# Pre-normalised mixer operands through DRAM, and pooling and retention-block steps moved beside the mixer units

A Trainium2 kernel in Tile, reviewed for correctness before it was run.

## The reference

~~~python
import jax, jax.numpy as jnp
from jax import lax
import numpy as np
D_MODEL = 1024
BATCH = 1
SEQ = 1024
DEPTH = 1
N_RET_HEADS = 4
RET_QK_DIM = 128
RET_V_DIM = 2 * RET_QK_DIM
RET_QK_W = N_RET_HEADS * RET_QK_DIM
RET_V_W = N_RET_HEADS * RET_V_DIM
CHUNK = 128
ROPE_BASE = 10000.0
POOL_WINDOWS = (2, 4, 8, 16)
POOL_GROUPS = len(POOL_WINDOWS)
POOL_GROUP_DIM = 128
POOL_W = POOL_GROUPS * POOL_GROUP_DIM
D_FF = 4 * D_MODEL
IN_COLS = 2 * RET_QK_W + 2 * RET_V_W + POOL_W + 2 * D_MODEL
EPS = 1e-6
kernel_name = "hybrid_retention_pool_gated_block"
def rmsnorm(x, g):
    xf = x.astype(jnp.float32)
    y = xf * lax.rsqrt(jnp.mean(xf * xf, axis=-1, keepdims=True) + EPS)
    return (y * g.astype(jnp.float32)).astype(x.dtype)
def rotary(x, pos):
    half = x.shape[-1] // 2
    inv_freq = ROPE_BASE ** (-jnp.arange(half, dtype=jnp.float32) * 2.0 / x.shape[-1])
    ang = pos.astype(jnp.float32)[:, None] * inv_freq[None, :]
    cos = jnp.cos(ang)[None, :, None, :]
    sin = jnp.sin(ang)[None, :, None, :]
    x1, x2 = x[..., :half], x[..., half:]
    return jnp.concatenate([x1 * cos - x2 * sin, x1 * sin + x2 * cos], axis=-1)
def retention_chunkwise(q, k, v):
    B, S, H, dk = q.shape
    dv = v.shape[-1]
    N = S // CHUNK
    log_gamma = jnp.log(1.0 - jnp.exp2(-5.0 - jnp.arange(H, dtype=jnp.float32)))
    qc = q.reshape(B, N, CHUNK, H, dk)
    kc = k.reshape(B, N, CHUNK, H, dk)
    vc = v.reshape(B, N, CHUNK, H, dv)
    idx = jnp.arange(CHUNK, dtype=jnp.float32)
    diff = idx[:, None] - idx[None, :]
    inner_decay = jnp.where(diff[None] >= 0,
                            jnp.exp(log_gamma[:, None, None] * jnp.maximum(diff, 0.0)[None]), 0.0)
    scores = jnp.einsum('bnchd,bnmhd->bnhcm', qc, kc) * inner_decay[None, None]
    inner = jnp.einsum('bnhcm,bnmhe->bnche', scores, vc)
    zeta = jnp.exp(log_gamma[:, None] * (CHUNK - 1.0 - idx)[None, :])
    xi = jnp.exp(log_gamma[:, None] * (idx + 1.0)[None, :])
    chunk_kv = jnp.einsum('bnmhd,hm,bnmhe->nbhde', kc, zeta, vc)
    chunk_decay = jnp.exp(log_gamma * CHUNK)[None, :, None, None]
    def step(state, kv):
        return state * chunk_decay + kv, state
    init = jnp.zeros((B, H, dk, dv), jnp.float32)
    _, prev_states = lax.scan(step, init, chunk_kv)
    cross = jnp.einsum('bnchd,hc,nbhde->bnche', qc, xi, prev_states)
    return (inner + cross).reshape(B, S, H, dv)
def multiscale_pool(u, w_grp, scale):
    B, S, _ = u.shape
    uf = u.astype(jnp.float32)
    cs = jnp.cumsum(uf, axis=1)
    t = jnp.arange(S)
    outs = []
    for g, w in enumerate(POOL_WINDOWS):
        sl = slice(g * POOL_GROUP_DIM, (g + 1) * POOL_GROUP_DIM)
        csg = cs[..., sl]
        shifted = jnp.pad(csg, ((0, 0), (w, 0), (0, 0)))[:, :S]
        cnt = jnp.minimum(t + 1, w).astype(jnp.float32)[None, :, None]
        outs.append((csg - shifted) / cnt - uf[..., sl])
    p = jnp.stack(outs, axis=2)
    y = jnp.einsum('bsgc,gcd->bsgd', p, w_grp.astype(jnp.float32)).reshape(B, S, POOL_W)
    return (y * scale.astype(jnp.float32)).astype(u.dtype)
def hybrid_layer(x, ln_mix, w_in, b_gate, gn_gain, w_ret_up, pool_w, pool_scale,
                 w_pool_up, w_o, ln_mlp, w_up, w_down):
    B, S, D = x.shape
    h = rmsnorm(x, ln_mix)
    z = h @ w_in
    o = 0
    q = z[..., o:o + RET_QK_W]; o += RET_QK_W
    k = z[..., o:o + RET_QK_W]; o += RET_QK_W
    v = z[..., o:o + RET_V_W]; o += RET_V_W
    g = z[..., o:o + RET_V_W]; o += RET_V_W
    pu = z[..., o:o + POOL_W]; o += POOL_W
    gate_logits = z[..., o:o + 2 * D]
    pos = jnp.arange(S)
    qh = rotary(q.astype(jnp.float32).reshape(B, S, N_RET_HEADS, RET_QK_DIM), pos) * (RET_QK_DIM ** -0.5)
    kh = rotary(k.astype(jnp.float32).reshape(B, S, N_RET_HEADS, RET_QK_DIM), pos)
    vh = v.astype(jnp.float32).reshape(B, S, N_RET_HEADS, RET_V_DIM)
    ret = retention_chunkwise(qh, kh, vh)
    mu = jnp.mean(ret, axis=-1, keepdims=True)
    var = jnp.mean(jnp.square(ret - mu), axis=-1, keepdims=True)
    ret_n = ((ret - mu) * lax.rsqrt(var + EPS)).reshape(B, S, RET_V_W) * gn_gain.astype(jnp.float32)
    y_ret = (jax.nn.silu(g.astype(jnp.float32)) * ret_n).astype(x.dtype) @ w_ret_up
    y_pool = multiscale_pool(pu, pool_w, pool_scale) @ w_pool_up
    gates = jax.nn.sigmoid(gate_logits + b_gate)
    mixed = gates[..., :D] * y_ret + gates[..., D:] * y_pool
    x = x + mixed @ w_o
    h2 = rmsnorm(x, ln_mlp)
    x = x + jnp.square(jax.nn.relu(h2 @ w_up)) @ w_down
    return x
def setup_inputs(seed: int = 0) -> dict:
    key = jax.random.key(seed)
    ks = jax.random.split(key, 16)
    L = DEPTH
    f32 = jnp.float32
    def nrm(k, shape, fan_in):
        return jax.random.normal(k, shape, f32) * (fan_in ** -0.5)
    def gain(k, shape):
        return 1.0 + 0.02 * jax.random.normal(k, shape, f32)
    return {
        "x": jax.random.normal(ks[0], (BATCH, SEQ, D_MODEL), f32),
        "ln_mix": gain(ks[1], (L, D_MODEL)),
        "w_in": nrm(ks[2], (L, D_MODEL, IN_COLS), D_MODEL),
        "b_gate": 0.02 * jax.random.normal(ks[3], (L, 2 * D_MODEL), f32),
        "gn_gain": gain(ks[4], (L, RET_V_W)),
        "w_ret_up": nrm(ks[5], (L, RET_V_W, D_MODEL), RET_V_W),
        "pool_w": nrm(ks[6], (L, POOL_GROUPS, POOL_GROUP_DIM, POOL_GROUP_DIM), POOL_GROUP_DIM),
        "pool_scale": gain(ks[7], (L, POOL_W)),
        "w_pool_up": nrm(ks[8], (L, POOL_W, D_MODEL), POOL_W),
        "w_o": nrm(ks[9], (L, D_MODEL, D_MODEL), D_MODEL),
        "ln_mlp": gain(ks[10], (L, D_MODEL)),
        "w_up": nrm(ks[11], (L, D_MODEL, D_FF), D_MODEL),
        "w_down": nrm(ks[12], (L, D_FF, D_MODEL), D_FF),
        "ln_final": gain(ks[13], (D_MODEL,)),
    }
def reference(x, ln_mix, w_in, b_gate, gn_gain, w_ret_up, pool_w, pool_scale,
              w_pool_up, w_o, ln_mlp, w_up, w_down, ln_final):
    for l in range(DEPTH):
        x = hybrid_layer(x, ln_mix[l], w_in[l], b_gate[l], gn_gain[l], w_ret_up[l],
                         pool_w[l], pool_scale[l], w_pool_up[l], w_o[l], ln_mlp[l],
                         w_up[l], w_down[l])
    return rmsnorm(x, ln_final)
_drawn_inputs = setup_inputs
def setup_inputs(seed=0):
    import zlib
    import numpy as np
    out = dict(_drawn_inputs(seed))
    spreads = {}
    factors = {'ln_mix': 3.295,
     'b_gate': 8.0,
     'gn_gain': 30.74,
     'pool_scale': 23.947,
     'ln_mlp': 12.996,
     'ln_final': 7.477}
    for name, (base, spread) in spreads.items():
        noise = np.random.default_rng([zlib.crc32(name.encode()), seed]).standard_normal(out[name].shape)
        drawn = base * np.exp(spread * noise) if base else spread * noise
        out[name] = __import__('jax').numpy.asarray(drawn.astype(out[name].dtype))
    for name, factor in factors.items():
        out[name] = (out[name] * factor).astype(out[name].dtype)
    return out
~~~

## The kernel before

This version passed the check below.

Parts that the change does not touch are left out, as marked.

~~~python
from contextlib import ExitStack
import numpy as np
import concourse.bass as bass
import concourse.tile as tile
from concourse import mybir
from concourse._compat import with_exitstack
from concourse.masks import make_identity
F32 = mybir.dt.float32
F32R = mybir.dt.float32r
AF = mybir.ActivationFunctionType
ALU = mybir.AluOpType
PSUM = bass.MemoryType.PSUM
P = 128
D = 1024
S = 1024
KT = D // P
TT = S // P
HALF = 512
NH = 4
DK = 128
DV = 256
CH = 128
WINDOWS = (2, 4, 8, 16)
DFF = 4096
NF = DFF // P
NJ = NF // 2
NLAST = 4
BUILD = ((0,), (1, 2), (3,), ())
POOLED = 3
RET = (5, 6, 7, 8)
EPS = 1e-6
GAMMA = [1.0 - 2.0 ** (-5.0 - h) for h in range(NH)]
V_LNM, V_GNG, V_BG, V_PSC, V_LNL, V_LNF, V_N = 0, 8, 16, 32, 36, 44, 52
@with_exitstack
def block_kernel(ctx: ExitStack, tc: tile.TileContext, a: dict, out: bass.AP):
    nc = tc.nc
    ctx.enter_context(nc.allow_low_precision("float32 operands are carried as exact pairs"))
    consts = ctx.enter_context(tc.tile_pool(name="consts", bufs=1))
    apool = ctx.enter_context(tc.tile_pool(name="apool", bufs=1))
    wpool = ctx.enter_context(tc.tile_pool(name="wpool", bufs=4))
    rpool = ctx.enter_context(tc.tile_pool(name="rpool", bufs=2))
    stat = ctx.enter_context(tc.tile_pool(name="stat", bufs=2))
    pmm = ctx.enter_context(tc.tile_pool(name="pmm", bufs=5, space=PSUM))
    paux = ctx.enter_context(tc.tile_pool(name="paux", bufs=3, space=PSUM))
    nc.scalar.preload_act_table_set("sigmoid_and_others")
    idle = apool.tile([P, HALF], mybir.dt.bfloat16, tag="a", name="idle", bufs=9)
    nc.vector.memset(idle, 0.0)
    awake = pmm.tile([P, HALF], F32, tag="mm", name="awake")
    for i in range(12):
        nc.tensor.matmul(awake, idle[:, :P], idle, start=True, stop=True)
    ident = consts.tile([P, P], F32, name="ident")
    make_identity(nc, ident)
    ones = consts.tile([P, 2], F32, name="ones")
    nc.gpsimd.memset(ones, 1.0)
    nhalf = consts.tile([P, 4], F32, name="nhalf")
    nc.gpsimd.memset(nhalf, -0.5)
    vec = consts.tile([P, V_N], F32, name="vec")
    decays = consts.tile([P, 3, NH], F32, name="decays")
    mask = consts.tile([P, NH, CH], F32, name="mask")
    corr = consts.tile([P, 4, 16], F32, name="corr")
    BUFS = {"h": 16, "r": 16, "a": 9}
    def a_tile(tag, name, dtype=F32, shape=(P, S)):
        return apool.tile(list(shape), dtype, tag=tag, name=name, bufs=BUFS[tag])
    def pair_tile(tag, name):
        return a_tile(tag, name, F32R, (P, 2, HALF))
    def mm_bank(name):
        return pmm.tile([P, HALF], F32, tag="mm", name=name)
    def aux_bank(name):
        return paux.tile([P, HALF], F32, tag="aux", name=name)
    def w_tile(name, dtype=F32R):
        return wpool.tile([P, 2 * S], dtype, tag="w", name=name)
    def load_raw(src, name):
        raw = rpool.tile([P, S], F32, tag="raw", name=f"raw_{name}")
        nc.sync.dma_start(raw, src)
        return raw
    def split_weights(raw, hi, lo, on_vector=False):
        if on_vector:
            nc.vector.tensor_copy(hi, raw)
        else:
            nc.scalar.activation(hi, raw, AF.Copy)
        nc.vector.tensor_tensor(lo, raw, hi.bitcast(F32), ALU.subtract)
    def load_split(src, hi, lo, name):
        split_weights(load_raw(src, name), hi, lo)
    def load_piece(src, name, cols=P, raw=None, on_vector=False):
        w = w_tile(name)
        raw = raw if raw is not None else load_raw(src, name)
        split_weights(raw, w[:, :S], w[:, S:], on_vector)
        return w.rearrange("p (s k j) -> p s k j", s=2, j=cols)
    def load_wide(src, name, raws=None):
        whi, wlo = w_tile(name + "_hi"), w_tile(name + "_lo")
        for i in range(2):
            sl = slice(i * S, (i + 1) * S)
            raw = raws[i] if raws else load_raw(src[i], f"{name}_{i}")
            split_weights(raw, whi[:, sl], wlo[:, sl])
        return [w.rearrange("p (k j) -> p k j", j=256) for w in (whi, wlo)]
    PASSES = ((0, 0), (0, 1), (1, 0))
    def product(ps, nk, stationary, moving):
        n = nk * len(PASSES)
        i = 0
        for k in range(nk):
            for sa, sb in PASSES:
# ... lines 102 to 104 left out
                i += 1
    def feature_major(ps, w, x, half, nk=KT, j0=0):
        product(
            ps, nk,
            lambda k, s: w[:, s, k, j0 : j0 + P],
            lambda k, s: x[k][half][:, s, :],
        )
    def split_pair(dst, src):
        nc.scalar.activation(dst[:, 0, :], src, AF.Copy)
        nc.vector.tensor_tensor(dst[:, 1, :], src, dst[:, 0, :].bitcast(F32), ALU.subtract)
    def split_scaled(dst, ps, scale):
        nc.scalar.activation(dst[:, 0, :], ps, AF.Copy, scale=scale)
        nc.vector.scalar_tensor_tensor(
            dst[:, 1, :], ps, scale, dst[:, 0, :].bitcast(F32), ALU.mult, ALU.subtract
        )
    def rstd_of(ssq, name, n):
        tag = f"rstd_{name}" if name[0] == "a" else "rstd"
        rstd = stat.tile([P, n], F32, tag=tag, name=f"rstd_{name}")
        if name[0] == "z":
            nc.scalar.activation(rstd, ssq, AF.Copy, scale=1.0 / D, bias=EPS)
        else:
            nc.vector.tensor_scalar(rstd, ssq, 1.0 / D, EPS, ALU.mult, ALU.add)
        nc.gpsimd.tensor_tensor(rstd, rstd, nhalf[:, :n], ALU.pow)
        return rstd
    def spread(rstd, n, name):
# ... lines 130 to 135 left out
    def token_rstd(sums, name):
        n = sums[0].shape[1] // P
        ps = aux_bank(f"sums_{name}")
        for t in range(n):
            for i, part in enumerate(sums):
                nc.tensor.matmul(
                    ps[:, t : t + 1], part[:, t * P : (t + 1) * P], ones[:, :1],
# ... lines 143 to 145 left out
    dram = ctx.enter_context(tc.tile_pool(name="dram", bufs=1, space=bass.MemoryType.DRAM))
    def dram_tile(name, shape):
        return dram.tile(list(shape), F32, name=name)
    def pair_dram(name, n):
        return dram_tile(name, (n, P, 2, HALF))
    def store_pair(dst, t):
        nc.gpsimd.dma_start(dst, t.bitcast(F32))
    def load_pair(t, src):
        nc.sync.dma_start(t.bitcast(F32), src)
    B11, B21, B22, T1, T2, T3, T4 = range(7)
    def seven(name, src, moving, done, late=False, after=None):
        raw = w_tile(f"raw_{name}", F32)
        nc.sync.dma_start(raw, src)
        raw = raw.rearrange("p (b j) -> p b j", b=4)
        a11, a12, a22, a21 = (raw[:, i, :] for i in range(4))
        tmp = w_tile(f"tmp_{name}", F32).rearrange("p (b j) -> p b j", b=4)
        p1, u2, u4, s3 = (tmp[:, i, :] for i in range(4))
        s1, s2, s4 = a21, a11, a12
        ws = {}
        def stationary(x, src, *adds):
            for dst, u, v in adds:
                nc.vector.tensor_tensor(dst, u, v, ALU.add)
            ws[x] = pair_tile("a", f"w{x}_{name}")
            split_pair(ws[x], src)
        def mult(ps, x, ks=range(4), start=True):
            for k in ks:
                for n, (sa, sb) in enumerate(PASSES):
                    nc.tensor.matmul(
                        ps, ws[x][:, sa, k * P : (k + 1) * P], moving[x][k][:, sb, :],
# ... lines 175 to 177 left out
        X, Y = mm_bank(f"ps_X{name}"), aux_bank(f"ps_Y{name}")
        Z, V = mm_bank(f"ps_Z{name}"), mm_bank(f"ps_V{name}")
        groups = {
            B11: (X, (a11,)),
            T2: (Y, (s2, (s3, a11, a21), (s1, a21, a22), (s2, s1, a11))),
            T1: (Z, (s1,)),
            T3: (V, (s3,)),
        }
        rest = range(4)
        if late:
            rest = (3,)
            for x, (ps, made) in groups.items():
                stationary(x, *made)
                mult(ps, x, range(3))
        def opening(x):
            ps, made = groups[x]
            if not late:
                stationary(x, *made)
            mult(ps, x, rest)
        def closing(ps, x, *made):
            stationary(x, *made)
            mult(ps, x, start=False)
        opening(B11)
        nc.scalar.activation(p1, X, AF.Copy)
        opening(T2)
        nc.vector.tensor_tensor(u2, p1, Y, ALU.subtract)
        closing(X, B21, a12)
        done(0, 0, X)
        if after:
            after()
        opening(T1)
        nc.vector.tensor_tensor(u4, u2, Z, ALU.add)
        opening(T3)
        done(1, 1, V, u4)
        closing(Z, B22, s4, (s4, a12, s2))
        done(0, 1, Z, u2)
        closing(V, T4, a22)
        done(1, 0, V, u2)
    def moving_blocks(lo, hi, given=True):
        l0, l1 = lo[:, :HALF], lo[:, HALF:]
        h0, h1 = hi[:, :HALF], hi[:, HALF:]
        if given:
            yield B11, l0
        nc.vector.tensor_tensor(l0, l0, l1, ALU.subtract)
        yield T1, l0
        nc.vector.tensor_tensor(l1, h1, l1, ALU.subtract)
        yield T3, l1
        if given:
            yield B22, h1
        nc.vector.tensor_tensor(h1, h1, l0, ALU.add)
        yield T2, h1
        if given:
            yield B21, h0
        nc.vector.tensor_tensor(h0, h1, h0, ALU.subtract)
        yield T4, h0
    xT = a["xT"].rearrange("(k p) t -> p k t", p=P)
    hT = [[None, None] for _ in range(KT)]
    nc.scalar.dma_start(vec, a["vec"])
    raw_q = rpool.tile([P, S], F32, tag="raw", name="raw_w_qT0")
    xt = [[None] * (KT // 2) for _ in range(2)]
    def load_xT(half, pairs=range(KT // 2)):
        for kp in pairs:
            xt[half][kp] = a_tile("r", f"xT{half}_{kp}", shape=(P, 2, HALF))
            nc.sync.dma_start(
                xt[half][kp], xT[:, 2 * kp : 2 * kp + 2, half * HALF : (half + 1) * HALF]
            )
    xs = []
    def load_x(half):
        for t in range(4 * half, 4 * half + 4):
            xs.append(a_tile("r", f"x_{t}"))
            nc.sync.dma_start(xs[t], a["x"][t * P : (t + 1) * P, :])
    xt[0][0] = a_tile("r", "xT0_0", shape=(P, 2, HALF))
    nc.sync.dma_start(raw_q[:, :HALF], a["w_fm"][0][:, :HALF])
    nc.scalar.dma_start(xt[0][0][:, 0, :], xT[:, 0, :HALF])
    nc.sync.dma_start(xt[0][0][:, 1, :], xT[:, 1, :HALF])
    load_xT(0, (1,))
    nc.sync.dma_start(raw_q[:, HALF:], a["w_fm"][0][:, HALF:])
    raw_k = load_raw(a["w_fm"][4], "w_kT0")
    load_xT(0, (2, 3))
    load_xT(1)
    R1 = a_tile("a", "R1")
    load_x(0)
    cosT, sinT = a_tile("r", "cosT"), a_tile("r", "sinT")
    nc.sync.dma_start(cosT, a["cosT"])
    nc.sync.dma_start(sinT, a["sinT"])
    raw_q1 = load_raw(a["w_fm"][1], "w_qT1")
    load_x(1)
    raw_v = [load_raw(a["w_v"][0][0], "w_v0_0")]
    raw_v.append(load_raw(a["w_v"][0][1], "w_v0_1"))
    for t, name in ((mask, "mask"), (decays, "decays"), (corr, "corr")):
        nc.sync.dma_start(t, a[name])
    def gained_half(half, ks=range(KT)):
        for k in ks:
            hT[k][half] = pair_tile("h", f"hT{k}_{half}")
            split_scaled(
                hT[k][half], xt[half][k // 2][:, k % 2, :], vec[:, V_LNM + k : V_LNM + k + 1]
            )
    w_q = w_tile("w_qT0").rearrange("p (s n) -> p s n", s=2)
    for sl in (slice(0, HALF), slice(HALF, S)):
        split_weights(raw_q[:, sl], w_q[:, 0, sl], w_q[:, 1, sl], on_vector=True)
        if sl.start == 0:
            gained_half(0, range(4))
    w_first = {"qT0": w_q.rearrange("p s (k j) -> p s k j", j=P)}
    w_first["kT0"] = load_piece(None, "w_kT0", raw=raw_k)
    gained_half(0, range(4, KT))
    gained_half(1)
    w_first["qT1"] = load_piece(None, "w_qT1", raw=raw_q1)
    rstd1 = []
    for half in range(2):
        sl = slice(half * HALF, (half + 1) * HALF)
        ssq = stat.tile([P, 4], F32, tag="ssq", name=f"ssq_a{half}")
        for t in range(4):
            xh = xs[half * 4 + t]
            nc.scalar.activation(xh, xh, AF.Square, accum_out=ssq[:, t : t + 1])
        rstd1.append(rstd_of(ssq, f"a{half}", 4))
        nc.vector.tensor_copy(R1[:, sl], spread(rstd1[half], 4, f"a{half}"))
        nc.vector.tensor_tensor(cosT[:, sl], cosT[:, sl], R1[:, sl], ALU.mult)
        nc.vector.tensor_tensor(sinT[:, sl], sinT[:, sl], R1[:, sl], ALU.mult)
    def rotary(*wanted):
        ws, dsts = {}, {}
        for col, name in wanted:
            w = w_first.pop(name, None)
            ws[name] = w if w is not None else load_piece(a["w_fm"][col], f"w_{name}")
            dsts[name] = a_tile("r", name)
        order = [(name, half) for half in range(2) for _, name in wanted]
        for name, half in order:
            dst = dsts[name]
            sl = slice(half * HALF, (half + 1) * HALF)
            ps = mm_bank(f"ps_{name}_{half}")
            feature_major(ps, ws[name], hT, half)
            tmp = a_tile("r", f"rot_{name}_{half}", shape=(P, HALF))
            nc.vector.tensor_tensor(dst[:, sl], ps, cosT[:, sl], ALU.mult)
            nc.vector.tensor_tensor(tmp[64:, :], ps[:64, :], sinT[:64, sl], ALU.mult)
            nc.vector.tensor_tensor(tmp[:64, :], ps[64:, :], sinT[64:, sl], ALU.mult)
            nc.vector.tensor_tensor(dst[:, sl], dst[:, sl], tmp, ALU.add)
        return [dsts[name] for _, name in wanted]
    def values(h):
        w = load_wide(a["w_v"][h], f"w_v{h}", raw_v if h == 0 else None)
        v = []
        for pr in range(TT // 2):
# ... lines 318 to 320 left out
            for i in range(2):
                c0 = (pr % 2 * 2 + i) * P
                product(
                    ps[:, i * DV : (i + 1) * DV], KT,
                    lambda k, s: hT[k][half][:, s, c0 : c0 + P],
                    lambda k, s: w[s][:, k, :],
                )
            for i in range(2):
# ... lines 329 to 331 left out
                )
            v.append(vt)
        return v
    def exact(ps, lhs, rhs, start=True, stop=True):
        for n, (sa, sb) in enumerate(PASSES):
            nc.tensor.matmul(
                ps, lhs(sa), rhs(sb), start=start and n == 0, stop=stop and n == len(PASSES) - 1
            )
    retn_dram = dram_tile("retn_dram", (KT, P, S))
    def retain(h, qT, kT, v):
        kz, scm = [], []
        for half in range(2):
            ps = aux_bank(f"ps_kt{h}_{half}")
            for t in range(4):
                c = half * 4 + t
                nc.tensor.transpose(
                    ps[:, t * CH : (t + 1) * CH], kT[:, c * CH : (c + 1) * CH], ident
                )
            kz.append(pair_tile("r", f"kz{h}_{half}"))
            split_scaled(kz[half], ps, decays[:, 0, h : h + 1])
            ps = aux_bank(f"ps_s{h}_{half}")
            for t in range(4):
                c = half * 4 + t
                sl = slice(c * CH, (c + 1) * CH)
                nc.tensor.matmul(
                    ps[:, t * CH : (t + 1) * CH], kT[:, sl], qT[:, sl], start=True, stop=True
                )
            pc = ps.rearrange("p (c i) -> p c i", i=CH)
            nc.vector.tensor_tensor(
                pc, pc, mask[:, h : h + 1, :].to_broadcast([P, 4, CH]), ALU.mult
            )
            scm.append(pair_tile("r", f"scm{h}_{half}"))
            split_pair(scm[half], ps)
        def chunk(pairs, c):
            return lambda s: pairs[c // 4][:, s, c % 4 * CH : (c % 4 + 1) * CH]
        def v_of(c):
            return lambda s: v[c // 2][:, s, c % 2, :]
        qp = [pair_tile("r", f"qp{h}_{i}") for i in range(2)]
        for i in range(2):
            split_pair(qp[i], qT[:, i * HALF : (i + 1) * HALF])
        st = a_tile("r", f"st{h}", shape=(P, 4, DV))
        sp = []
        decay = float(GAMMA[h] ** CH)
        for pr in range(4):
            ps = aux_bank(f"ps_kv{h}_{pr}")
            sp.append(a_tile("r", f"sp{h}_{pr}", F32R, (P, 2, 2, DV)))
            for c in range(pr * 2, min(pr * 2 + 2, TT - 1)):
                i = c % 2
                pc = ps[:, i * DV : (i + 1) * DV]
                exact(pc, chunk(kz, c), v_of(c))
                new = st[:, c % 4, :]
                if c == 0:
                    nc.vector.tensor_copy(new, pc)
                else:
                    nc.vector.scalar_tensor_tensor(
                        new, st[:, (c - 1) % 4, :], decay, pc, ALU.mult, ALU.add
                    )
                split_pair(sp[pr][:, :, i, :], new)
        def st_of(c):
            return lambda s: sp[(c - 1) // 2][:, s, (c - 1) % 2, :]
        rn = []
        for half in range(2):
            rt = a_tile("a", f"rn{h}_{half}", shape=(P, 4, DV))
            bst = stat.tile([P, 4, 6], F32, tag="bst", name=f"bst{h}_{half}", bufs=2)
            mv = stat.tile([P, 4, 2], F32, tag="mv", name=f"mv{h}_{half}", bufs=2)
            rs = stat.tile([P, 4], F32, tag="rs", name=f"rs{h}_{half}", bufs=2)
            for pr in range(2):
                ps = aux_bank(f"ps_ret{h}_{half}_{pr}")
                for i in range(2):
                    c = half * 4 + pr * 2 + i
                    pc = ps[:, i * DV : (i + 1) * DV]
                    exact(pc, chunk(scm, c), v_of(c), stop=c == 0)
                    if c > 0:
                        exact(pc, chunk(qp, c), st_of(c), start=False)
                nc.scalar.activation(
                    rt[:, 2 * pr : 2 * pr + 2, :].rearrange("p c e -> p (c e)"), ps, AF.Copy
                )
            for t in range(4):
                nc.vector.bn_stats(bst[:, t, :], rt[:, t, :])
                nc.vector.bn_aggr(mv[:, t, :], bst[:, t, :])
            nc.vector.tensor_scalar(
                rs, mv[:, :, 1], decays[:, 2, h : h + 1], EPS, ALU.mult, ALU.add
            )
            nc.gpsimd.tensor_tensor(rs, rs, nhalf, ALU.pow)
            nc.vector.tensor_scalar(rs, rs, decays[:, 1, h : h + 1], None, ALU.mult)
            nb = stat.tile([P, 4], F32, tag="nb", name=f"nb{h}_{half}", bufs=2)
            nc.vector.scalar_tensor_tensor(nb, mv[:, :, 0], -1.0, rs, ALU.mult, ALU.mult)
            for t in range(4):
                nc.scalar.activation(
                    rt[:, t, :], rt[:, t, :], AF.Identity,
                    bias=nb[:, t : t + 1], scale=rs[:, t : t + 1],
                )
            rn.append(rt)
        return rn
    def transposed(h, rn):
        for e in range(2):
            dst = a_tile("a", f"retn{h}_{e}")
            for half in range(2):
                ps = aux_bank(f"ps_rt{h}_{e}_{half}")
                for t in range(4):
                    nc.tensor.transpose(
                        ps[:, t * P : (t + 1) * P], rn[half][:, t, e * P : (e + 1) * P], ident
                    )
                nc.scalar.activation(dst[:, half * HALF : (half + 1) * HALF], ps, AF.Copy)
            nc.gpsimd.dma_start(retn_dram[2 * h + e], dst)
    SUMS = (T2, T1, T3, T4)
    hx_dram = pair_dram("hx_dram", 16)
    def mixed_blocks(k):
        blocks = []
        for f in (k, k + 4):
            xf = a_tile("a", f"xf{f}")
            nc.gpsimd.dma_start(xf, a["xT"][f * P : (f + 1) * P, :])
            nc.scalar.activation(xf, xf, AF.Copy, scale=vec[:, V_LNM + f : V_LNM + f + 1])
            blocks.append(xf)
        for x, src in moving_blocks(*blocks, given=False):
            t = pair_tile("a", f"hs{x}_{k}")
            split_pair(t, src)
            store_pair(hx_dram[4 * SUMS.index(x) + k], t)
    q, k, v = [None] * NH, [None] * NH, [None] * NH
    q[0], k[0] = rotary((0, "qT0"), (NH, "kT0"))
    (q[1],) = rotary((1, "qT1"))
    v[0] = values(0)
    for h in range(NH):
        n = h + 1
        if n < NH:
            if n > 1:
                (q[n],) = rotary((n, f"qT{n}"))
            (k[n],) = rotary((NH + n, f"kT{n}"))
        rn = retain(h, q[h], k[h], v[h])
        if n < NH:
            transposed(h, rn)
        if n < NH:
            v[n] = values(n)
        for i in BUILD[h]:
            mixed_blocks(i)
    pw_raw = rpool.tile([P, HALF], F32, tag="raw", name="pw_raw")
    pw = pair_tile("r", "pw")
    nc.gpsimd.dma_start(pw_raw, a["pool_w"])
    split_pair(pw, pw_raw)
    yp_dram = pair_dram("yp_dram", 8)
    us = []
    def pool_input(g):
        w = load_piece(a["w_fm"][8 + g], f"w_pu{g}")
        u = a_tile("a", f"u{g}")
        for half in range(2):
            sl = slice(half * HALF, (half + 1) * HALF)
            ps = mm_bank(f"ps_pu{g}_{half}")
            feature_major(ps, w, hT, half)
            nc.vector.tensor_tensor(u[:, sl], ps, R1[:, sl], ALU.mult)
        us.append(u)
    def pool(g):
        win = WINDOWS[g]
        cur = u = us[g]
        two = w_tile(f"win{g}", F32).rearrange("p (i t) -> p i t", i=2)
        step = 1
        while step < win:
            nx = two[:, (step.bit_length() - 1) % 2, :]
            nc.vector.tensor_copy(nx[:, :step], cur[:, :step])
            nc.vector.tensor_tensor(nx[:, step:], cur[:, step:], cur[:, : S - step], ALU.add)
            cur = nx
            step *= 2
        nc.vector.tensor_tensor(cur[:, :16], cur[:, :16], corr[:, g, :], ALU.mult)
        nc.vector.scalar_tensor_tensor(cur, cur, 1.0 / win, u, ALU.mult, ALU.subtract)
        for half in range(2):
            pooled = pair_tile("a", f"pooled{g}_{half}")
            split_pair(pooled, cur[:, half * HALF : (half + 1) * HALF])
            ps = aux_bank(f"ps_pw{g}_{half}")
            exact(ps, lambda s: pw[:, s, g * P : (g + 1) * P], lambda s: pooled[:, s, :])
            dst = pair_tile("a", f"yps{g}_{half}")
            split_scaled(dst, ps, vec[:, V_PSC + g : V_PSC + g + 1])
            store_pair(yp_dram[2 * g + half], dst)
    hx = [[None] * 4 for _ in range(7)]
    for k in range(4):
        hx[B11][k], hx[B21][k], hx[B22][k] = hT[k][0], hT[k + 4][0], hT[k + 4][1]
    for g in range(4):
        pool_input(g)
    for g in range(POOLED):
        pool(g)
    for i, x in enumerate(SUMS):
        for k in range(4):
            hx[x][k] = pair_tile("r", f"hx{x}_{k}")
            load_pair(hx[x][k], hx_dram[4 * i + k])
    transposed(NH - 1, rn)
    ret_dram = dram_tile("ret_dram", (KT, P, S))
    sg_dram = dram_tile("sg_dram", (2 * KT, P, S))
    def mixer_unit(i, late=False, after=None):
        swish = i < 4
        f0 = i if swish else (i - 4) // 4 * KT + i % 4
        tiles = (f0, f0 + 4)
        o = [a_tile("h", f"mx{i}_{f}") for f in tiles]
        if swish:
            for m, f in enumerate(tiles):
                nc.gpsimd.dma_start(o[m], retn_dram[f])
        left = [2, 2]
        def done(m, half, ps, add=None):
            sl = slice(half * HALF, (half + 1) * HALF)
            dst, f = o[m][:, sl], tiles[m]
            sign = -1.0 if m else 1.0
            if swish:
                t = rpool.tile([P, 2, HALF], F32, tag="raw", name=f"sw{f}_{half}")
                z, sig = t[:, 0, :], t[:, 1, :]
            else:
                z = ps if add is None else dst
            y = ps
            if add is not None:
                nc.vector.tensor_tensor(z, add, ps, ALU.add)
                y = z
            if swish:
                nc.vector.scalar_tensor_tensor(z, y, sign, R1[:, sl], ALU.mult, ALU.mult)
                nc.scalar.activation(sig, z, AF.Sigmoid)
                nc.vector.scalar_tensor_tensor(
                    dst, dst, vec[:, V_GNG + f : V_GNG + f + 1], sig, ALU.mult, ALU.mult
                )
                nc.vector.tensor_tensor(dst, dst, z, ALU.mult)
            else:
                nc.vector.tensor_tensor(z, y, R1[:, sl], ALU.mult)
                nc.scalar.activation(
                    dst, z, AF.Sigmoid, scale=sign, bias=vec[:, V_BG + f : V_BG + f + 1]
                )
            left[m] -= 1
            if not left[m]:
                nc.gpsimd.dma_start(ret_dram[f] if swish else sg_dram[f], o[m])
        seven(f"mx{i}", a["w_mix"][i], hx, done, late=late, after=after)
    ORDER = (B11, T2, T1, T3, B21, B22, T4)
    rx_dram = pair_dram("rx_dram", 28)
    rx = [[None] * 4 for _ in range(7)]
    def ret_blocks(k):
        blocks = []
        for f in (k, k + 4):
            r = rpool.tile([P, S], F32, tag="raw", name=f"r{f}")
            nc.sync.dma_start(r, ret_dram[f])
            blocks.append(r)
        for x, src in moving_blocks(*blocks):
            t = pair_tile("a", f"rs{x}_{k}")
            split_pair(t, src)
            store_pair(rx_dram[4 * ORDER.index(x) + k], t)
    def load_rx():
        for i, x in enumerate(ORDER):
            for k in range(4):
                rx[x][k] = pair_tile("h" if x in (B11, T1, B22) else "r", f"rx{x}_{k}")
                load_pair(rx[x][k], rx_dram[4 * i + k])
    for i in range(12):
        mixer_unit(i, late=i == 0, after=load_rx if i == 11 else None)
        if i + POOLED < 4:
            pool(i + POOLED)
        if i in RET:
            ret_blocks(RET.index(i))
    m_dram = dram_tile("m_dram", (KT, P, S))
    def ret_unit(i, after=None):
        tiles = (i, i + 4)
        o = [a_tile("h", f"m{f}") for f in tiles]
        for m, f in enumerate(tiles):
            nc.gpsimd.dma_start(o[m], sg_dram[f])
        left = [2, 2]
        def done(m, half, ps, add=None):
            dst, y = o[m][:, half * HALF : (half + 1) * HALF], ps
            if add is not None:
                y = rpool.tile([P, HALF], F32, tag="raw", name=f"yr{tiles[m]}_{half}")
                nc.vector.tensor_tensor(y, add, ps, ALU.add)
            nc.vector.scalar_tensor_tensor(
                dst, y, -1.0 if m else 1.0, dst, ALU.mult, ALU.mult
            )
            left[m] -= 1
            if not left[m]:
                nc.gpsimd.dma_start(m_dram[tiles[m]], o[m])
        seven(f"ret{i}", a["w_ret"][i], rx, done, late=i == 0, after=after)
    ypT = []
    def load_pooled():
        for i in range(8):
            y = pair_tile("r", f"ypT{i}")
            load_pair(y, yp_dram[i])
            ypT.append(y)
    for i in range(4):
        ret_unit(i, after=load_pooled if i == 3 else None)
    ypT = [ypT[i : i + 2] for i in range(0, 8, 2)]
    mixT = []
    for f in range(KT):
        if f % 2 == 0:
            w = load_piece(a["w_pool"][f // 2], f"w_po{f}", cols=256)
        sm = w_tile(f"sm{f}", F32).rearrange("p (i t) -> p i t", i=2)
        nc.sync.dma_start(sm[:, 0, :], sg_dram[KT + f])
        nc.sync.dma_start(sm[:, 1, :], m_dram[f])
        pairs = []
        for half in range(2):
            y, m = (sm[:, i, half * HALF : (half + 1) * HALF] for i in range(2))
            ps = mm_bank(f"ps_yp{f}_{half}")
            feature_major(ps, w, ypT, half, nk=4, j0=(f % 2) * P)
            nc.vector.tensor_tensor(y, y, ps, ALU.mult)
            nc.vector.tensor_tensor(m, m, y, ALU.add)
            dst = pair_tile("h", f"mixT{f}_{half}")
            split_pair(dst, m)
            pairs.append(dst)
        mixT.append(pairs)
    x1_dram = dram_tile("x1_dram", (KT, P, S))
    act_dram = [dram_tile(f"act_dram{i}", (NJ, P, 2, HALF)) for i in range(3)]
    act_dram.append(dram_tile("act_dram3", (NJ, P, HALF)))
    sums2 = a_tile("a", "sums2", shape=(P, 2, HALF))
    def add_squares(sums, src, first, name, spare=None):
        if first:
            nc.scalar.activation(sums, src, AF.Square)
        else:
            sq = (spare or mm_bank)(f"sq_{name}")[:, : src.shape[1]]
            nc.scalar.activation(sq, src, AF.Square)
            nc.vector.tensor_tensor(sums, sums, sq, ALU.add)
    h2 = [[None] * 4 for _ in range(7)]
    for k in range(4):
# ... lines 638 to 642 left out
        for f, half in order:
            if f not in ws:
                x1[f] = a_tile("a", f"x1_{f}")
                nc.gpsimd.dma_start(x1[f], a["xT"][f * P : (f + 1) * P, :])
                ws[f] = load_piece(a["w_o"][f], f"w_o{f}")
                gained[f] = a_tile("r", f"gained{f}")
            sl = slice(half * HALF, (half + 1) * HALF)
            ps = mm_bank(f"ps_o{f}_{half}")
            feature_major(ps, ws[f], mixT, half)
            nc.vector.tensor_tensor(x1[f][:, sl], x1[f][:, sl], ps, ALU.add)
            add_squares(sums2[:, half, :], x1[f][:, sl], f == 0, f"{f}_{half}")
            nc.scalar.activation(
                gained[f][:, sl], x1[f][:, sl], AF.Copy,
                scale=vec[:, V_LNL + f : V_LNL + f + 1],
            )
        for f in (k, k + 4):
            nc.gpsimd.dma_start(x1_dram[f], x1[f])
        for x, src in moving_blocks(gained[k], gained[k + 4]):
            h2[x][k] = pair_tile("r" if k < 2 else "h", f"mv{x}_{k}")
            split_pair(h2[x][k], src)
    R2 = a_tile("a", "R2")
    for half in range(2):
        sl = slice(half * HALF, (half + 1) * HALF)
        nc.vector.tensor_copy(R2[:, sl], token_rstd([sums2[:, half, :]], f"b{half}"))
    def up(j):
        o = [a_tile(t, f"act{i}_{j}", shape=(P, 2, HALF)) for i, t in enumerate("rrhh")]
        b11, t2, b21, t1, t3, b22, t4 = (o[i // 2][:, i % 2, :] for i in range(7))
        R = [R2[:, :HALF], R2[:, HALF:]]
        def squared_relu(dst, src, half, op):
            nc.vector.scalar_tensor_tensor(dst, src, 0.0, R[half], op, ALU.mult)
            nc.scalar.activation(dst, dst, AF.Square)
        def done(m, half, ps, add=None):
            dst = ((b11, t3), (b21, b22))[m][half]
            if add is not None:
                nc.vector.tensor_tensor(dst, add, ps, ALU.add)
            squared_relu(dst, ps if add is None else dst, half, ALU.min if m else ALU.max)
            if (m, half) == (0, 1):
                nc.vector.tensor_tensor(t1, b11, t3, ALU.subtract)
                nc.vector.tensor_tensor(t3, b22, t3, ALU.subtract)
                nc.vector.tensor_tensor(t2, b22, t1, ALU.add)
                nc.gpsimd.dma_start(act_dram[0][j], o[0])
                nc.gpsimd.dma_start(act_dram[2][j], o[2])
            if (m, half) == (1, 0):
                nc.vector.tensor_tensor(t4, t2, b21, ALU.subtract)
                nc.gpsimd.dma_start(act_dram[1][j], o[1])
                nc.gpsimd.dma_start(act_dram[3][j], t4)
        seven(
            f"up{j}", a["w_up"][j], h2, done, late=j == 0,
            after=begin_down if j == NJ - 1 else None,
        )
    outT = out.rearrange("(f p) t -> f p t", p=P)
    UNITS = range(4)
    T0, TH = slice(0, HALF), slice(HALF, S)
    x1 = [None] * KT
    def load_x1(i):
        t = w_tile(f"x1b_{i}", F32).rearrange("p (h t) -> p h t", h=2)
# ... lines 699 to 720 left out
    def row_sums(j, name):
        t = rpool.tile([P, 2, HALF], F32, tag="raw", name=f"{name}{j}")
# ... lines 723 to 769 left out
    for j in range(NJ):
        up(j)
    def step(banks, wx, j, start=True, units=UNITS, c0=0, n=HALF):
        w, x = wx
        for i in units:
# ... lines 775 to 785 left out
    def spare(name):
        return a_tile("h", name, shape=(P, HALF))
    def run(n, j, first, second=None, start=(True, True)):
        prepare(n + 3)
        for banks, wx, st in zip((first, second), ready[n], start):
# ... lines 791 to 797 left out
    X, Y = four("ps_dnX"), four("ps_dnY", "aux")
# ... lines 799 to 807 left out
    Z = four("ps_dnZ", "aux")
# ... lines 809 to 819 left out
    V = four("ps_dnV")
# ... lines 821 to 931 left out
def kernel(**inputs):
# ... lines 933 to 962 left out
    aps = {
        k[3:-5]: nc.dram_tensor(k, v.shape, mybir.dt.from_np(v.dtype), kind="ExternalInput").ap()
        for k, v in arrays.items()
    }
    out = nc.dram_tensor("out_0_dram", (D, S), F32, kind="ExternalOutput").ap()
# ... lines 968 to 972 left out
~~~

## The change

The mixer's moving blocks are now built from x already multiplied by its gain and by the token rstd held in `R1`. All seven blocks go through `hx_dram`, so the per-result multiply by `R1` leaves the mixer's epilogue. The pool inputs are parked in `u_dram`, and the four pool steps and four `ret_blocks` steps are spread over the mixer units by a table. The pool weights are split per group into the slot that the retention mask no longer needs, and the signed group-norm gain is prepared once in `gng`.

~~~diff
--- before.py
+++ after.py
@@ -24,11 +24,13 @@
 DFF = 4096
 NF = DFF // P
 NJ = NF // 2
 NLAST = 4
-BUILD = ((0,), (1, 2), (3,), ())
-POOLED = 3
-RET = (5, 6, 7, 8)
+BUILD = ((0,), (1,), (2, 3), ())
+BESIDE = {
+    1: ("pool", 0), 3: ("pool", 1), 4: ("ret", 0), 5: ("pool", 2),
+    6: ("ret", 1), 7: ("pool", 3), 8: ("ret", 2), 9: ("ret", 3),
+}
 EPS = 1e-6
 GAMMA = [1.0 - 2.0 ** (-5.0 - h) for h in range(NH)]
 V_LNM, V_GNG, V_BG, V_PSC, V_LNL, V_LNF, V_N = 0, 8, 16, 32, 36, 44, 52
 @with_exitstack
@@ -55,9 +57,9 @@
     nhalf = consts.tile([P, 4], F32, name="nhalf")
     nc.gpsimd.memset(nhalf, -0.5)
     vec = consts.tile([P, V_N], F32, name="vec")
     decays = consts.tile([P, 3, NH], F32, name="decays")
-    mask = consts.tile([P, NH, CH], F32, name="mask")
+    mask = consts.tile([P, NH, CH], F32, tag="mask", name="mask")
     corr = consts.tile([P, 4, 16], F32, name="corr")
     BUFS = {"h": 16, "r": 16, "a": 9}
     def a_tile(tag, name, dtype=F32, shape=(P, S)):
         return apool.tile(list(shape), dtype, tag=tag, name=name, bufs=BUFS[tag])
@@ -212,23 +214,20 @@
         closing(Z, B22, s4, (s4, a12, s2))
         done(0, 1, Z, u2)
         closing(V, T4, a22)
         done(1, 0, V, u2)
-    def moving_blocks(lo, hi, given=True):
+    def moving_blocks(lo, hi):
         l0, l1 = lo[:, :HALF], lo[:, HALF:]
         h0, h1 = hi[:, :HALF], hi[:, HALF:]
-        if given:
-            yield B11, l0
+        yield B11, l0
         nc.vector.tensor_tensor(l0, l0, l1, ALU.subtract)
         yield T1, l0
         nc.vector.tensor_tensor(l1, h1, l1, ALU.subtract)
         yield T3, l1
-        if given:
-            yield B22, h1
+        yield B22, h1
         nc.vector.tensor_tensor(h1, h1, l0, ALU.add)
         yield T2, h1
-        if given:
-            yield B21, h0
+        yield B21, h0
         nc.vector.tensor_tensor(h0, h1, h0, ALU.subtract)
         yield T4, h0
     xT = a["xT"].rearrange("(k p) t -> p k t", p=P)
     hT = [[None, None] for _ in range(KT)]
@@ -433,21 +432,23 @@
                         ps[:, t * P : (t + 1) * P], rn[half][:, t, e * P : (e + 1) * P], ident
                     )
                 nc.scalar.activation(dst[:, half * HALF : (half + 1) * HALF], ps, AF.Copy)
             nc.gpsimd.dma_start(retn_dram[2 * h + e], dst)
-    SUMS = (T2, T1, T3, T4)
-    hx_dram = pair_dram("hx_dram", 16)
+    ORDER = (B11, T2, T1, T3, B21, B22, T4)
+    hx_dram = pair_dram("hx_dram", 28)
     def mixed_blocks(k):
         blocks = []
         for f in (k, k + 4):
             xf = a_tile("a", f"xf{f}")
             nc.gpsimd.dma_start(xf, a["xT"][f * P : (f + 1) * P, :])
-            nc.scalar.activation(xf, xf, AF.Copy, scale=vec[:, V_LNM + f : V_LNM + f + 1])
+            nc.vector.scalar_tensor_tensor(
+                xf, xf, vec[:, V_LNM + f : V_LNM + f + 1], R1, ALU.mult, ALU.mult
+            )
             blocks.append(xf)
-        for x, src in moving_blocks(*blocks, given=False):
+        for x, src in moving_blocks(*blocks):
             t = pair_tile("a", f"hs{x}_{k}")
             split_pair(t, src)
-            store_pair(hx_dram[4 * SUMS.index(x) + k], t)
+            store_pair(hx_dram[4 * ORDER.index(x) + k], t)
     q, k, v = [None] * NH, [None] * NH, [None] * NH
     q[0], k[0] = rotary((0, "qT0"), (NH, "kT0"))
     (q[1],) = rotary((1, "qT1"))
     v[0] = values(0)
@@ -463,26 +464,22 @@
         if n < NH:
             v[n] = values(n)
         for i in BUILD[h]:
             mixed_blocks(i)
-    pw_raw = rpool.tile([P, HALF], F32, tag="raw", name="pw_raw")
-    pw = pair_tile("r", "pw")
-    nc.gpsimd.dma_start(pw_raw, a["pool_w"])
-    split_pair(pw, pw_raw)
     yp_dram = pair_dram("yp_dram", 8)
-    us = []
+    u_dram = dram_tile("u_dram", (4, P, S))
     def pool_input(g):
         w = load_piece(a["w_fm"][8 + g], f"w_pu{g}")
         u = a_tile("a", f"u{g}")
         for half in range(2):
             sl = slice(half * HALF, (half + 1) * HALF)
             ps = mm_bank(f"ps_pu{g}_{half}")
             feature_major(ps, w, hT, half)
             nc.vector.tensor_tensor(u[:, sl], ps, R1[:, sl], ALU.mult)
-        us.append(u)
+        nc.gpsimd.dma_start(u_dram[g], u)
     def pool(g):
         win = WINDOWS[g]
-        cur = u = us[g]
+        cur = u = load_raw(u_dram[g], f"u{g}")
         two = w_tile(f"win{g}", F32).rearrange("p (i t) -> p i t", i=2)
         step = 1
         while step < win:
             nx = two[:, (step.bit_length() - 1) % 2, :]
@@ -491,30 +488,35 @@
             cur = nx
             step *= 2
         nc.vector.tensor_tensor(cur[:, :16], cur[:, :16], corr[:, g, :], ALU.mult)
         nc.vector.scalar_tensor_tensor(cur, cur, 1.0 / win, u, ALU.mult, ALU.subtract)
+        pw = consts.tile([P, 2, P], F32R, tag="mask", name=f"pw{g}")
+        pw_raw = rpool.tile([P, P], F32, tag="raw", name=f"pw_raw{g}")
+        nc.sync.dma_start(pw_raw, a["pool_w"][:, g * P : (g + 1) * P])
+        split_pair(pw, pw_raw)
         for half in range(2):
             pooled = pair_tile("a", f"pooled{g}_{half}")
             split_pair(pooled, cur[:, half * HALF : (half + 1) * HALF])
             ps = aux_bank(f"ps_pw{g}_{half}")
-            exact(ps, lambda s: pw[:, s, g * P : (g + 1) * P], lambda s: pooled[:, s, :])
+            exact(ps, lambda s: pw[:, s, :], lambda s: pooled[:, s, :])
             dst = pair_tile("a", f"yps{g}_{half}")
             split_scaled(dst, ps, vec[:, V_PSC + g : V_PSC + g + 1])
             store_pair(yp_dram[2 * g + half], dst)
     hx = [[None] * 4 for _ in range(7)]
-    for k in range(4):
-        hx[B11][k], hx[B21][k], hx[B22][k] = hT[k][0], hT[k + 4][0], hT[k + 4][1]
     for g in range(4):
         pool_input(g)
-    for g in range(POOLED):
-        pool(g)
-    for i, x in enumerate(SUMS):
+    for i, x in enumerate(ORDER):
         for k in range(4):
-            hx[x][k] = pair_tile("r", f"hx{x}_{k}")
+            hx[x][k] = pair_tile("h" if x in (B11, B21, B22) else "r", f"hx{x}_{k}")
             load_pair(hx[x][k], hx_dram[4 * i + k])
     transposed(NH - 1, rn)
     ret_dram = dram_tile("ret_dram", (KT, P, S))
     sg_dram = dram_tile("sg_dram", (2 * KT, P, S))
+    gng = stat.tile([P, 2, KT], F32, tag="gng", name="gng", bufs=1)
+    for m in range(2):
+        nc.vector.tensor_scalar(
+            gng[:, m, :], vec[:, V_GNG : V_GNG + KT], -1.0 if m else 1.0, None, ALU.mult
+        )
     def mixer_unit(i, late=False, after=None):
         swish = i < 4
         f0 = i if swish else (i - 4) // 4 * KT + i % 4
         tiles = (f0, f0 + 4)
@@ -526,34 +528,31 @@
         def done(m, half, ps, add=None):
             sl = slice(half * HALF, (half + 1) * HALF)
             dst, f = o[m][:, sl], tiles[m]
             sign = -1.0 if m else 1.0
+            y = ps
             if swish:
                 t = rpool.tile([P, 2, HALF], F32, tag="raw", name=f"sw{f}_{half}")
                 z, sig = t[:, 0, :], t[:, 1, :]
             else:
-                z = ps if add is None else dst
-            y = ps
+                z = dst
             if add is not None:
                 nc.vector.tensor_tensor(z, add, ps, ALU.add)
                 y = z
             if swish:
-                nc.vector.scalar_tensor_tensor(z, y, sign, R1[:, sl], ALU.mult, ALU.mult)
-                nc.scalar.activation(sig, z, AF.Sigmoid)
+                nc.scalar.activation(sig, y, AF.Sigmoid, scale=sign)
                 nc.vector.scalar_tensor_tensor(
-                    dst, dst, vec[:, V_GNG + f : V_GNG + f + 1], sig, ALU.mult, ALU.mult
-                )
-                nc.vector.tensor_tensor(dst, dst, z, ALU.mult)
+                    dst, dst, gng[:, m, f : f + 1], sig, ALU.mult, ALU.mult
+                )
+                nc.vector.tensor_tensor(dst, dst, y, ALU.mult)
             else:
-                nc.vector.tensor_tensor(z, y, R1[:, sl], ALU.mult)
                 nc.scalar.activation(
-                    dst, z, AF.Sigmoid, scale=sign, bias=vec[:, V_BG + f : V_BG + f + 1]
+                    dst, y, AF.Sigmoid, scale=sign, bias=vec[:, V_BG + f : V_BG + f + 1]
                 )
             left[m] -= 1
             if not left[m]:
                 nc.gpsimd.dma_start(ret_dram[f] if swish else sg_dram[f], o[m])
         seven(f"mx{i}", a["w_mix"][i], hx, done, late=late, after=after)
-    ORDER = (B11, T2, T1, T3, B21, B22, T4)
     rx_dram = pair_dram("rx_dram", 28)
     rx = [[None] * 4 for _ in range(7)]
     def ret_blocks(k):
         blocks = []
@@ -571,12 +570,11 @@
                 rx[x][k] = pair_tile("h" if x in (B11, T1, B22) else "r", f"rx{x}_{k}")
                 load_pair(rx[x][k], rx_dram[4 * i + k])
     for i in range(12):
         mixer_unit(i, late=i == 0, after=load_rx if i == 11 else None)
-        if i + POOLED < 4:
-            pool(i + POOLED)
-        if i in RET:
-            ret_blocks(RET.index(i))
+        if i in BESIDE:
+            step, n = BESIDE[i]
+            (pool if step == "pool" else ret_blocks)(n)
     m_dram = dram_tile("m_dram", (KT, P, S))
     def ret_unit(i, after=None):
         tiles = (i, i + 4)
         o = [a_tile("h", f"m{f}") for f in tiles]
~~~

## The check

The check is the build for the chip, then a run in the instruction-level simulator with its race detector on. The run must end, and the outputs must be finite and agree with the reference within bounds. The ways it can end:

A. it passes
B. a data race: two accesses to the same memory (SBUF, PSUM or DRAM) that nothing orders, a PSUM bank conflict among them
C. a semaphore race: a wait that different increments can meet, or an increment or clear that is not ordered with a wait and can change what the wait sees
D. deadlock or hang: instructions wait on each other for ever, whether the build finds the cycle, the simulator stops, or the run times out
E. NaN or inf turns up in an output or on the way
F. wrong values: finite, but they differ from the reference by more than the check allows
G. a read of memory that was never written or still holds another tile's data, or an access out of bounds
H. the build refuses the kernel: no space, an operand or instruction that the hardware rules do not allow, or a check of the builder such as low-precision accumulation
I. the chip stops the program with an error

## The review, before the run

**Algebra of the pre-scaled operands.** `R1` is constant down the partitions and indexed by token, and `xf` is feature-major, so the `scalar_tensor_tensor` with `vec` and `R1` gives the normalised h. The product is linear in the moving operand, so `done` may drop its `R1` multiply.
- Swish: the result was silu(sign·y)·retn·gain. It is now `sig = sigmoid(sign*y)`, then `dst*gng[:, m, f]*sig`, then `dst*y`. With `gng[:, 1, :] = -gain` the products are equal. `f` runs 0..7, inside KT = 8, and `V_GNG` 8..15 stops at `V_BG`.
- Gates: `Sigmoid(scale=sign, bias)` is read from PSUM or from `dst`. `z` is assigned before use in each branch.

**Blocks in DRAM.** `moving_blocks` yields l0, h1 and h0 for B11, B22 and B21 before overwriting each. These match the old `hT[k][0]`, `hT[k+4][1]` and `hT[k+4][0]`. `BUILD` covers k = 0, 1, 2, 3, so 7·4 = 28 entries are written. Writer and reader both use `4 * ORDER.index(x) + k`. Tile orders the gpsimd store before the sync load, as it already does for `rx_dram`.

**Slots, counted in code order.**
- "h" (16): `hT` holds 16 until `pool_input(3)`. Then `hx` takes 12 and the `mx` tiles take the other 4. This matches the old split, where 12 `hT` tiles stayed live.
- "r" (16): four sums × 4 = 16 `hx` tiles. `pw` no longer needs a seventeenth.
- "a" (9): `mixed_blocks` needs `R1`, two `xf` and one `hs` at a time. The peak near unit 0 is `rn` 2, `retn` 1 and four late weights. Each `u{g}` is released by its store.
- "raw" (2): `u` is last read by the `scalar_tensor_tensor` before `pw_raw` is written. `ret_blocks` holds two and each swish `done` holds one.
- "w" (4): two per unit plus `win`.
- "mm" (5): X, Z and V. "aux" (3): Y and `ps_pw`.
- "mask" (1): the mask's last reader is `retain(3)`. Each `pw{g}` ends with its own `exact` calls.

**Unit 11.** `load_rx` asks for 12 "h" tiles while four `hx[B22]` and `mx11_4` are live, and `mx11_8`'s partner is first written later. Eleven are free at once. The rest wait for `closing(Z, B22, ...)`, which needs neither `rx` nor that second output tile. The "r" loads wait on T1, T3 and T4 in the same acyclic way. The previous version had this same count.

**Schedule table.** `ret_blocks(k)` reads `ret_dram[k]` and `[k+4]`, written by unit k. It runs after units 4, 6, 8 and 9, and `load_rx` comes at 11. The pools run after units 1, 3, 5 and 7, and `yp_dram` is read in `ret_unit(3)`. The module-scope name `step` is rebound by the later `def step`.

**PSUM.** In swish `done(0,0,X)` ScalarE reads X for the sigmoid. VectorE then needs `sig` before its own read of X, so the reads are ordered. Each VectorE instruction has one PSUM input. Z and V are read before the closing matmuls that Tile orders after them.

**Shapes.** `pw` is [128, 2, 128], 1 KiB in a 2 KiB slot. `pool_w[:, g*P:(g+1)*P]` fits `pw_raw`. F32R tiles loaded through a bitcast were already in use.

**Least trusted place: SBUF space for `gng`.** apool is 41·4096 = 167936 bytes, wpool 32768 and rpool 8192, together 208896. The consts are about 3168 at 32-byte padding, and the visible stat tags about 640. That is 212704 of roughly 212992 (the Trainium skill's "SBUF — State Buffer" page gives about 208 KiB usable). `gng` adds 64. It fits by the visible lines, but the omitted tail could hold another small tile. Sharing the mask slot avoids a further 1 KiB that would not have fitted.

**Numerics.** The hi/lo split keeps the same relative precision, and the values are only rescaled by an rstd near 1.

Chances: A 86%, B 2%, C 1%, D 4%, E 1%, F 2%, G 1%, H 3%, I 0%.
Forecast: A

## The result

The version passed the check.

## An earlier try

An earlier version of this change deadlocked:

~~~text
DeadlockException: Deadlock detected!
Tile hx6_3_2943 (needed by I-2944, InstDMACopy from kernel.py::156) is waiting for a slot of tag 'r' of pool 'apool' (bufs=16); all of that tag's slots are held by hx3_0_2905, hx3_1_2907, hx3_2_2909, hx3_3_2911, hx4_0_2897, hx4_1_2899, hx4_2_2901, hx4_3_2903, hx5_0_2913, hx5_1_2915, hx5_2_2917, hx5_3_2919, hx6_0_2937, hx6_1_2939, hx6_2_2941, pw_2647.
Tile mx2_6_3297 (needed by I-3299, InstDMACopy from kernel.py::526) is waiting for a slot of tag 'h' of pool 'apool' (bufs=16); all of that tag's slots are held by hx0_0_2889, hx0_1_2891, hx0_2_2893, hx0_3_2895, hx1_0_2921, hx1_1_2923, hx1_2_2925, hx1_3_2927, hx2_0_2929, hx2_1_2931, hx2_2_2933, hx2_3_2935, mx0_4_2980, mx1_1_3123, mx1_5_3124, mx2_2_3296.
If the tiles on a line above must be live at the same time, raise bufs= for their tag or give some of them another tag.
  line 966, in kernel: with tile.TileContext(nc, schedule_with_timeline_sim=True) as tc:
~~~

From that version to this one:

~~~diff
--- before.py
+++ after.py
@@ -52,19 +52,19 @@
         nc.tensor.matmul(awake, idle[:, :P], idle, start=True, stop=True)
     ident = consts.tile([P, P], F32, name="ident")
     make_identity(nc, ident)
     ones = consts.tile([P, 2], F32, name="ones")
     nc.gpsimd.memset(ones, 1.0)
     nhalf = consts.tile([P, 4], F32, name="nhalf")
     nc.gpsimd.memset(nhalf, -0.5)
     vec = consts.tile([P, V_N], F32, name="vec")
     decays = consts.tile([P, 3, NH], F32, name="decays")
-    mask = consts.tile([P, NH, CH], F32, name="mask")
+    mask = consts.tile([P, NH, CH], F32, tag="mask", name="mask")
     corr = consts.tile([P, 4, 16], F32, name="corr")
     BUFS = {"h": 16, "r": 16, "a": 9}
     def a_tile(tag, name, dtype=F32, shape=(P, S)):
         return apool.tile(list(shape), dtype, tag=tag, name=name, bufs=BUFS[tag])
     def pair_tile(tag, name):
         return a_tile(tag, name, F32R, (P, 2, HALF))
     def mm_bank(name):
         return pmm.tile([P, HALF], F32, tag="mm", name=name)
     def aux_bank(name):
@@ -459,22 +459,18 @@
                 (q[n],) = rotary((n, f"qT{n}"))
             (k[n],) = rotary((NH + n, f"kT{n}"))
         rn = retain(h, q[h], k[h], v[h])
         if n < NH:
             transposed(h, rn)
         if n < NH:
             v[n] = values(n)
         for i in BUILD[h]:
             mixed_blocks(i)
-    pw_raw = rpool.tile([P, HALF], F32, tag="raw", name="pw_raw")
-    pw = pair_tile("r", "pw")
-    nc.gpsimd.dma_start(pw_raw, a["pool_w"])
-    split_pair(pw, pw_raw)
     yp_dram = pair_dram("yp_dram", 8)
     u_dram = dram_tile("u_dram", (4, P, S))
     def pool_input(g):
         w = load_piece(a["w_fm"][8 + g], f"w_pu{g}")
         u = a_tile("a", f"u{g}")
         for half in range(2):
             sl = slice(half * HALF, (half + 1) * HALF)
             ps = mm_bank(f"ps_pu{g}_{half}")
             feature_major(ps, w, hT, half)
@@ -487,23 +483,27 @@
         step = 1
         while step < win:
             nx = two[:, (step.bit_length() - 1) % 2, :]
             nc.vector.tensor_copy(nx[:, :step], cur[:, :step])
             nc.vector.tensor_tensor(nx[:, step:], cur[:, step:], cur[:, : S - step], ALU.add)
             cur = nx
             step *= 2
         nc.vector.tensor_tensor(cur[:, :16], cur[:, :16], corr[:, g, :], ALU.mult)
         nc.vector.scalar_tensor_tensor(cur, cur, 1.0 / win, u, ALU.mult, ALU.subtract)
+        pw = consts.tile([P, 2, P], F32R, tag="mask", name=f"pw{g}")
+        pw_raw = rpool.tile([P, P], F32, tag="raw", name=f"pw_raw{g}")
+        nc.sync.dma_start(pw_raw, a["pool_w"][:, g * P : (g + 1) * P])
+        split_pair(pw, pw_raw)
         for half in range(2):
             pooled = pair_tile("a", f"pooled{g}_{half}")
             split_pair(pooled, cur[:, half * HALF : (half + 1) * HALF])
             ps = aux_bank(f"ps_pw{g}_{half}")
-            exact(ps, lambda s: pw[:, s, g * P : (g + 1) * P], lambda s: pooled[:, s, :])
+            exact(ps, lambda s: pw[:, s, :], lambda s: pooled[:, s, :])
             dst = pair_tile("a", f"yps{g}_{half}")
             split_scaled(dst, ps, vec[:, V_PSC + g : V_PSC + g + 1])
             store_pair(yp_dram[2 * g + half], dst)
     hx = [[None] * 4 for _ in range(7)]
     for g in range(4):
         pool_input(g)
     for i, x in enumerate(ORDER):
         for k in range(4):
             hx[x][k] = pair_tile("h" if x in (B11, B21, B22) else "r", f"hx{x}_{k}")
~~~

## Why

**The "r" slots of `apool`: what the earlier try decides.** The diff between the two tries changes only the pool weights, which are now loaded per group from sync into another slot, and the explicit tag on `mask`. In the failed try `pw` was one "r" tile, written before the `hx` loads. Then come the loads, units 0 to 11, and `pool(0)` to `pool(3)` after units 1, 3, 5 and 7.

The loads put T2, T1, T3 and T4 into "r": 4 × 4 = 16 tiles. With `pw` that makes 17 claims on 16 slots. The tool shows `hx6_3` waiting while fifteen `hx` tiles and `pw_2647` hold every slot. `pw` is free only after `pool(3)`.

`hx6_3` is read by `closing(V, T4, a22)` of unit 0, and `done(1, 0, V, u2)` after it completes `mx0_4`. Later in code order, `mx2_6` of unit 2 waits for an "h" slot, and `mx0_4` is among its holders. Unit 2 therefore cannot begin fully, and `pool(3)` stands behind it in code. Tiles of one tag are first written in code order, so the "raw" tile into which `pool(3)` loads `u` comes after those of the earlier `done` calls, and unit 0's `done(1, 0, V, u2)` is one of them. That closes the cycle.

The kernel before also made 17 "r" claims and passed. There `pool(3)` came directly after unit 0, read `us[g]` from SBUF and needed no result of unit 0. By the code, `pw` could be released while unit 0's T4 products still waited. Moving the pool steps among the units, with their inputs loaded through "raw", turned a harmless wait into a cycle.

**What replaced it.** Each group's weights are now `consts.tile([P, 2, P], F32R, tag="mask", ...)`. The mask's last reader in the lines shown is in `retain`, whose last call precedes every `pool`. Each `pw{g}` ends with the two `exact` calls of its own `pool(g)`, which need nothing from a later step. "r" then holds exactly 16 `hx` tiles. One more "r" tile held until a late step, as `pw` was, would make a seventeenth claim again (not run).

**The "h" slots.** B11, B21 and B22 take 12 of 16, which leaves four for two units' outputs. In unit 11 `load_rx` asks for 12 more. The four `hx[B22]` tiles and the unit's first output are live, so 11 are free. The twelfth waits for `closing(Z, B22, ...)`, which reads no `rx` tile. The kernel before had the same count.

**Values.** `mixed_blocks` multiplies by `R1` once, and all seven blocks now come from `hx_dram`. Keeping the three old aliases to `hT` would have mixed normalised and un-normalised operands in one seven-product scheme and given wrong values (not run). `pool_input` still reads `hT`, so it rightly keeps its `R1` multiply. In the swish branch the sign sits in `scale=sign` and in `gng[:, m, f : f + 1]`; without the second the m = 1 tiles would come out negated (not run).

**DRAM order.** `u_dram` and `hx_dram` are written from the gpsimd queue and read from sync. Tile tracks them as DRAM tiles, and the race detector raised nothing. Each `ret_blocks(k)` follows unit k in `BESIDE`, and `ret_blocks(3)` after unit 9 precedes `load_rx`.

**PSUM.** ScalarE reads `y` for the sigmoid. VectorE's `dst * y` reads `dst`, which the previous instruction made from `sig`, so the two reads of one bank are ordered.

**Not settled.** No run shows how much SBUF is left, nor whether a separate 1 KiB tag for `pw` would have fitted. No run with a different `BESIDE` table is shown, and no timing.

## On a chip

The pass does not show that ScalarE's sigmoid on a chip is close enough to the reference: the Trainium skill's "ScalarE: Activation LUTs" page gives sigmoid a generation budget of 40 ULP, and nothing shown says whether the simulator models that table. Whether moving the pool and `ret_blocks` steps gains time is also open, since no timing is shown.

## The review in hindsight

The forecast was right. The step that decided it was the slot count: "four sums × 4 = 16 `hx` tiles. `pw` no longer needs a seventeenth." That is the fault the earlier try ran into, and the review closed it together with the lifetime of the mask slot.

Sixteen claims on sixteen slots settle "r" for this version. The count alone does not show that a seventeenth would deadlock, because the kernel before also had seventeen claims and passed. What matters there is where the last reader of the extra tile stands in code; the review placed the last readers of the new `pw{g}` and had no need to follow the old one. It gave its least trust to SBUF space for `gng`, whereas the earlier try shows that slots of "r", now full at 16 of 16, were a tight resource as well.

Two details are wrong. The review names unit 11's outputs "`mx11_4`" and "`mx11_8`"; `f0 = i if swish else (i - 4) // 4 * KT + i % 4` gives 11, so the tiles are `mx11_11` and `mx11_15`. The argument, one output live and the other written later, still stands. It also calls `step` a module-scope name, but it is a local of `block_kernel`, and `pool` has its own.

## What to carry to other kernels

When a step is moved later in the code, recount the tag of every tile that the step is the last to read, over the whole stretch up to its new place. A tag may be oversubscribed safely only while the step that frees the slot needs nothing from the instruction that waits for it, neither data nor, through the order in which other tags hand out their slots, a place to write. A tile whose last reader has already passed is a candidate to lend its slot to a small late operand, as `mask` does for `pw`; check that the operand fits and that each borrower is released without waiting for a later step.
